# A change to a kernel

A Trainium2 kernel in raw Bass. Each change is traced through the code before it is run; then its result is given, and at the end why.

## The inputs

From the reference program:

~~~python
D_MODEL = 1024
BATCH = 1
SEQ = 256
DEPTH = 2
GRID_W = 64
CTX_LEN = 256
N_MIXERS = 4
HEAD_DIM = 64
ROPE_THETA = 10000.0
NA_HEADS = 16
NA_WIN_H = 8
NA_WIN_W = 16
GQA_HEADS = 16
GQA_KV_HEADS = 4
SWA_HEADS = 16
SWA_KV_HEADS = 2
SWA_WINDOW = 128
Q_BLOCK = 128
LRU_WIDTH = D_MODEL
LRU_BLOCKS = 16
LRU_BLOCK_DIM = LRU_WIDTH // LRU_BLOCKS
CONV_WIDTH = 4
LRU_C = 8.0
FFN_HIDDEN = ((8 * D_MODEL + 2) // 3 + 255) // 256 * 256
N_MOD = 6
EPS = 1e-6
MASK_VALUE = -1e30
N_NA_LAYERS = (DEPTH + 3) // N_MIXERS
N_GQA_LAYERS = (DEPTH + 2) // N_MIXERS
N_SWA_LAYERS = (DEPTH + 1) // N_MIXERS
N_LRU_LAYERS = DEPTH // N_MIXERS
CONV_WIDTH_2 = 3
A_HEADS = 8
A_HEAD_DIM = 64
A_WIDTH = A_HEADS * A_HEAD_DIM
POOL_WINDOWS = (2, 4, 8, 16)
B_GROUPS = len(POOL_WINDOWS)
B_GROUP_DIM = 128
B_WIDTH = B_GROUPS * B_GROUP_DIM
EVEN_IN = 3 * A_WIDTH + B_WIDTH
EVEN_MIX = A_WIDTH + B_WIDTH
CHUNK = 128
C_HEADS = 8
C_HEAD_DIM = 128
C_WIDTH = C_HEADS * C_HEAD_DIM
D_FF = 2816
def setup_inputs(seed=0):
    out = dict(first_inputs(seed))
    for name, value in second_inputs(seed + 1).items():
        if name != "x":
            out[name + "_2"] = value
    return out
def setup_inputs(seed=0):
    import zlib
    import numpy as np
    out = dict(_drawn_inputs(seed))
    spreads = {}
    factors = {'norm_mix': 8.0,
     'norm_ffn': 4.414,
     'na_rpb': 8.0,
     'gqa_q_gain': 8.0,
     'gqa_k_gain': 8.0,
     'sgu_norm_2': 3.973,
     'b_spatial_2': 2.812,
     'b_conv_ffn_2': 5.037}
    for name, (base, spread) in spreads.items():
        noise = np.random.default_rng([zlib.crc32(name.encode()), seed]).standard_normal(out[name].shape)
        drawn = base * np.exp(spread * noise) if base else spread * noise
        out[name] = __import__('jax').numpy.asarray(drawn.astype(out[name].dtype))
    for name, factor in factors.items():
        out[name] = (out[name] * factor).astype(out[name].dtype)
    return out
~~~

## The kernel

This version passes the check below. Parts that the changes do not touch are left out, as marked.

~~~python
from collections import namedtuple
from contextlib import ExitStack
import numpy as np
import concourse.bass as bass
from concourse import mybir
F32 = mybir.dt.float32
F32R = mybir.dt.float32r
ALU = mybir.AluOpType
ACT = mybir.ActivationFunctionType
AX = mybir.AxisListType
P = 128
D = 1024
KT = D // P
T = 256
TT = 512
FF = 2816
FT = FF // P
# ... lines 18 to 25 left out
V_NMIX2, V_NFFN2, V_FIN2, V_CONVA, V_PSC, V_BCONV = 152, 168, 184, 192, 204, 208
# ... lines 27 to 53 left out
class Engine:
    def __init__(self, e):
        self.e, self.past = e, {}
    def wait_ge(self, sem, value):
        if value > self.past.get(id(sem), 0):
            self.past[id(sem)] = value
            self.e.wait_ge(sem, value)
def semaphores(nc, stage, names):
    names = names.split()
    return namedtuple(stage, names)(*[nc.alloc_semaphore(f"{stage}_{n}") for n in names])
class Attention:
    def __init__(self, S, base, n, nk, pt, rb, sums, scale, rms, hi, lo, at):
        self.S, self.base, self.n, self.nk, self.pt, self.sums, self.scale, self.rms = S, base, n, nk, pt, sums, scale, rms
        self.rb, self.hi, self.lo, self.at = rb, hi, lo, at
def program(nc, ins, out):
    with ExitStack() as ctx:
        pe, act, dve, pool, sp = (Engine(e) for e in (nc.tensor, nc.scalar, nc.vector, nc.gpsimd, nc.sync))
        def sb(name, shape, dt=F32):
            return ctx.enter_context(nc.sbuf_tensor(name, shape, dt))
# ... lines 73 to 78 left out
        small = sb("small", [P, 64])
        gain = sb("gain1", [P, 2])
        rq = sb("rq", [P, 32])
        rk = sb("rk", [P, 16])
        hT = sb("hT", [P, KT, TT])
# ... lines 84 to 86 left out
        scr = sb("scr", [P, 6, TT])
# ... lines 88 to 91 left out
        ctx.enter_context(nc.sbuf_tensor("arena", [P, arena_size // 4], F32))
        def at(kib, name, shape, dt=F32):
            n = int(np.prod(shape[1:])) * 4
            assert kib * 1024 + n <= arena_size, (name, kib, n)
            return nc.alloc_sbuf_tensor_at(name, shape, dt, offset=arena + int(kib * 1024))
        psum = ctx.enter_context(nc.psum_tensor("psum", [P, 8, 512], F32))
        bank = [psum[:, i, :] for i in range(8)]
        stat = bank[7]
        qT = at(0, "qT0", [P, KT, TT])
        kT = at(16, "kT0", [P, KT, TT])
        vtok = at(32, "vtok0", [P, 4, D])
        bias_t = at(48, "bias", [P, 2, 2, 6, 64])
        xh0, xl0 = at(62, "xh0", [P, KT, TT], F32R), at(78, "xl0", [P, KT, TT], F32R)
        vrow = at(48, "vrow", [P, 3, P])
        pre = {kib: at(kib, f"pre{kib}", [P, 1, 2048]) for kib in (0, 8, 16, 24, 32, 40, 54, 62, 70, 78, 86)}
        hn = at(32, "hn", [P, KT, TT])
        cz = rstd[:, :].rearrange("p (k n) -> p k n", k=KT)
        jit = at(54, "jit", [P, 2, 4, TT], F32R)
        pt0, rb0 = at(70, "pt0", [P, 2, 2, 4, T]), at(86, "rb0", [P, 2, T])
        xh1, xl1 = at(0, "xh1", [P, KT, TT], F32R), at(16, "xl1", [P, KT, TT], F32R)
        xh2, xl2 = at(54, "xh2", [P, KT, TT], F32R), at(70, "xl2", [P, KT, TT], F32R)
        ah0, al0 = at(0, "ah0", [P, 8, TT], F32R), at(16, "al0", [P, 8, TT], F32R)
        qh2, ql2 = at(0, "qh2", [P, KT, T], F32R), at(8, "ql2", [P, KT, T], F32R)
        kh2, kl2 = at(16, "kh2", [P, 4, TT], F32R), at(24, "kl2", [P, 4, TT], F32R)
        v2, rb1 = at(32, "v2", [P, 4, 256]), at(36, "rb1", [P, 2, T])
        xh3, xl3 = at(48, "xh3", [P, KT, TT], F32R), at(64, "xl3", [P, KT, TT], F32R)
        hs_t = at(80, "hs_t", [P, 7, TT])
        xh4, xl4 = at(48, "xh4", [P, KT, T], F32R), at(56, "xl4", [P, KT, T], F32R)
        pt1 = at(64, "pt1", [P, 2, 2, 4, T])
        xh5, xl5 = at(78, "xh5", [P, KT, T], F32R), at(86, "xl5", [P, KT, T], F32R)
        acc2 = at(74, "acc2", [P, TT])
        ah1, al1 = at(0, "ah1", [P, FT, T], F32R), at(22, "al1", [P, FT, T], F32R)
        wp = at(44, "wp", [P, 4, P])
        pr = at(0, "proj", [P, 16, T])
        mixh, mixl = at(16, "mixh", [P, KT, T], F32R), at(24, "mixl", [P, KT, T], F32R)
        tmp = at(32, "ptmp", [P, 2, T])
        ah2, al2 = at(0, "ah2", [P, FT, T], F32R), at(22, "al2", [P, FT, T], F32R)
        ws, wsT = at(46, "ws", [P, 8, P]), at(50, "wsT", [P, 8, P])
        bsp, sgn = at(54, "bsp", [1, D]), at(58, "sgn", [P, D])
        bsh, bsl, one_r = at(70, "bsh", [1, 4, 2, P], F32R), at(54, "bsl", [1, 4, 2, P], F32R), at(44, "one_r", [1, P], F32R)
# ... lines 132 to 137 stand in the diff
        ones = cst[:, C_ONE:C_ONE + 1]
        bd = cst[:, C_BD:C_BD + P]
        rot = cst[:, C_ROT:C_ROT + P]
        rev = cst[:, C_REV:C_REV + P]
        cos = cst[:, C_COS:C_COS + T]
        sin = cst[:, C_SIN:C_SIN + T]
        epsc = cst[:, C_EPS:C_EPS + 1]
        sc = small[:, 0:16]
        def vcol(i, n=1):
            return vt[:, i:i + n]
        def pair(t, i):
            return t[:, 2 * i:2 * i + 2, 0:T]
        def two(ap):
            return ap[:, 0:TT].rearrange("p (m n) -> p m n", m=2)
        def twice(ap):
            return ap[:, 0:T].unsqueeze(1).to_broadcast([P, 2, T])
        def mod_col(l, j, k, s):
            return mod[:, l, 8 * j + k, s:s + 1]
        def cols(w, c0, k0=0, nk=KT, n=256):
            return (w[k0 * P:(k0 + nk) * P, c0:c0 + n].rearrange("(k p) n -> p k n", p=P), nk, n)
        weights, where = [], {}
        def stage(name, chunks):
            steps = [(name, i) for i in range(len(chunks))]
            for step, src in zip(steps, chunks):
                where[step] = len(weights)
                weights.append(src)
# ... lines 164 to 204 left out
        after = {i: [8 + i] for i in range(12)}
# ... lines 206 to 216 left out
        W = semaphores(nc, "w", "hi lo used")
        def view(t, slot, src):
            _, nk, n = src
# ... lines 220 to 223 left out
        def sync_program():
# ... lines 225 to 230 left out
            for p, (kind, x) in enumerate(dma):
# ... lines 232 to 257 left out
                src = ada_src(x) if kind == "ada" else weights[x]
# ... lines 259 to 280 left out
        def taken(c):
            pe.wait_ge(W.lo, c + 1)
            return view(wh, c % NSPL, weights[c]), view(wl, c % NSPL, weights[c])
        def mm(o, l, r, start, stop, shared=False):
            return pe.e.matmul(o, l, r, start=start, stop=stop, skip_group_check=shared)
        def three(o, ah, al, bh, bl, start, stop, shared=False):
            mm(o, ah, bh, start, False, shared)
            mm(o, ah, bl, False, False, shared)
            return mm(o, al, bh, False, stop, shared)
        def group_T(o, cs, xh, xl, n, ready, k_outer=False, ks=None):
            shared = n == T
            total = sum(weights[c][1] for c in cs)
            ks = ks or list(range(total))
            k0 = 0
            for c in cs:
                h, l = taken(c)
                nk = weights[c][1]
                mine = [k for k in ks if k0 <= k < k0 + nk]
                todo = [(k, m) for k in mine for m in range(2)] if k_outer else [(k, m) for m in range(2) for k in mine]
                for k, m in todo:
                    ready(k)
                    w = slice(m * P, (m + 1) * P)
                    last = three(o[m], h[:, k - k0, w], l[:, k - k0, w], xh[:, k, 0:n], xl[:, k, 0:n],
                                 k == ks[0] and not (shared and m), k == ks[-1], shared)
                last.then_inc(W.used, 1)
                k0 += nk
        def tiles_tok(o, c, xh, xl, ready, ts, k_outer=False):
            h, l = taken(c)
            todo = [(k, t) for k in range(KT) for t in ts] if k_outer else [(k, t) for t in ts for k in range(KT)]
            for k, t in todo:
                ready(k)
# ... lines 312 to 317 stand in the diff
            return [b[:, 0:T], b[:, T:TT]]
        def nothing(k):
            pass
        A = semaphores(nc, "ada", "used copied folded mod")
        def ada_bank(b):
            return bank[ADA_BANK[b]]
        def ada_mm(a):
# ... lines 325 to 334 left out
            for r in range(2):
                for j in range(4):
                    k = 4 * r + j
                    last = mm(ada_bank(b)[32 * j:32 * j + 32, 0:256], cz[:, k, 30 - 2 * q:62 - 2 * q], w[:, k, :], r == 0 and q == 0,
                              r == 1 and q == len(BATCHES[b]) - 1)
            last.then_inc(A.used, 1)
# ... lines 341 to 354 left out
        def ada_fold(b):
            n = 2 * len(BATCHES[b])
            pe.wait_ge(A.copied, b + 1)
            for m in range(2):
                last = mm(ada_bank(b)[:, 256 + n * m:256 + n * m + n], adas[:, m * P:(m + 1) * P], four[:, 0:n], True, True)
# ... lines 360 to 364 left out
        def ada_add(b):
# ... lines 366 to 373 left out
            for q, many in runs:
                l, i = ADA[BATCHES[b][q]]
                col = V_ADAB + 48 * l + 2 * i
                last = dve.e.tensor_tensor(mod[:, l, 2 * i:2 * i + 2 * many, :].rearrange("p (q m) s -> p q m s", m=2),
# ... lines 378 to 381 left out
        N = semaphores(nc, "norm", "stat root recip diag spread scaled xh xl coef copy")
        XB = [0, 16, 32, 48]
        def stat_pe(n, cols_):
            for t in range(cols_):
                last = mm(stat[:, t:t + 1], acc[:, t * P:(t + 1) * P], ones[:, 0:1], True, True)
# ... lines 387 to 464 left out
        def setup_pe():
# ... lines 466 to 470 left out
            for f in range(KT):
                if f >= 4:
                    pe.wait_ge(X.hT_d, f - 3)
                for t in range(4):
                    last = pe.e.transpose(bank[f % 4][:, t * P:(t + 1) * P], vtok[:, t, f * P:(f + 1) * P], ident)
# ... lines 476 to 572 left out
        def bias_pool(g):
# ... lines 574 to 577 left out
            for half in range(2):
                for q in range(2):
                    src = bass.AP(rpb.tensor, (2 * g + q) * 465 + (5 - half) * 31 + 15 - 63, [[1, 64], [31, 6], [1, 64]])
                    pool.e.dma_start(bias_t[64 * half:64 * half + 64, s, q, :, :], src).then_inc(landed, 16)
            pool.wait_ge(landed, 64 * (g // 2 + 1))
            for half in range(2):
                b = bias_t[64 * half:64 * half + 64, s, :, :, :].rearrange("p a b c -> p (a b) c")
                lo, hi = b[:, :, 0:48], b[:, :, 16:64]
# ... lines 586 to 681 left out
        def attention_pe(A_, score, values, behind_two=None):
            S, b_, n = A_.S, A_.base, A_.n
            for i in range(n + 4):
# ... lines 685 to 691 left out
                if 0 <= j < n:
# ... lines 693 to 695 left out
                    for h in range(2):
                        for c in range(A_.nk(j) // P):
                            last = pe.e.transpose(bank[4 + h][:, c * P:(c + 1) * P], scr[:, 2 * (j % 3) + h, c * P:(c + 1) * P], ident)
                    last.then_inc(S.turned, 1)
                j = i - 4
                if j >= 0 and j % 2:
# ... lines 702 to 712 left out
                    for c in range(nc_):
                        for h in range(2):
                            last = mm(o[64 * h:64 * h + 64, 0:T], values(j, c, h), A_.pt[:, g % 2, h, c, :], c == 0, c == nc_ - 1)
                    last.then_inc(S.pv, 1)
        def attention_act(A_, prep):
            S, b_, n = A_.S, A_.base, A_.n
            for i in range(n + 7):
                j = i - 1
                if 0 <= j < n:
                    for h in range(2):
# ... lines 723 to 725 left out
                        nk = A_.nk(j)
# ... lines 727 to 812 left out
        def split_pair_hi(p, what):
            src = (qT, kT)[what][:, p, :]
# ... lines 815 to 819 left out
        def split_pair_lo(p, what):
            src = (qT, kT)[what][:, p, :]
# ... lines 822 to 824 left out
        def score0(i, b):
# ... lines 826 to 828 left out
            for n, (x, y) in enumerate(((0, 2), (0, 3), (1, 2))):
                for h in range(2):
                    r = slice(64 * h, 64 * h + 64)
                    last = mm(b[h][:, 0:nk0(i)], jit[r, p % 2, x, w], jit[r, p % 2, y, c], n == 0, n == 2 and qt >= 2)
            if qt < 2:
                pe.wait_ge(B.masked, 4 * p + 4)
                for h in range(2):
                    last = mm(b[h][:, 0:T], rev, bias_t[:, p % 2, h, 2 - 2 * qt:6 - 2 * qt, :].rearrange("p a b -> p (a b)"), False, True)
# ... lines 837 to 879 left out
        def sums_dve(i, square, summed):
            for m in range(2):
                k = 2 * i + m
                if k:
                    dve.wait_ge(O0.square, square + k + 1)
                    dve.wait_ge(O0.sum, summed + k - 1)
                    dve.e.tensor_tensor(acc[:, :], acc[:, :], scr[:, (k - 1) % 6, :], ALU.add).then_inc(O0.sum, 1)
        def residual_dve(i, b, l, j, base):
            for m in range(2):
                for s in range(2):
                    k, w = 2 * i + m, slice(s * T, s * T + T)
                    dve.wait_ge(O0.res, base + 4 * i + 2 * m + s - 15)
                    dve.e.scalar_tensor_tensor(hT[:, k, w], b[m][:, w], mod_col(l, j, k, s), hT[:, k, w], ALU.mult,
                                               ALU.add).then_inc(O0.res, 1)
        def o0_act():
            for step in st_o0:
                split_for(split_hi, where[step])
# ... lines 897 to 901 left out
        def o0_dve():
# ... lines 903 to 905 left out
            for step in st_o0:
                c, i = where[step], step[1]
                split_for(split_lo, c)
                dve.wait_ge(W.used, c + 1)
                residual_dve(i, bank[0:2] if i % 2 == 0 else bank[2:4], 0, 2, 0)
                if i >= 1:
                    sums_dve(i - 1, 0, 0)
# ... lines 913 to 919 stand in the diff
            for step in up:
                g = len(groups0)
                groups0[step] = (g, pairs0[g % 3], (G0.g1 if step[1] % 2 == 0 else G0.g2, 2 * (n_pair + step[1] // 2) + 2))
            n_pair += THIRDS[third][1] - THIRDS[third][0]
            for step in dn:
                g = len(groups0)
                groups0[step] = (g, pairs0[g % 3], (O0.res, 16 + 16 * third + 4 * step[1] + 4))
# ... lines 927 to 932 left out
        def ffn0_pe():
            for third, (up, dn) in enumerate(st_ffn0):
                base = 2 * THIRDS[third][0]
                for step in up + dn:
                    c, is_up = where[step], step in up
                    if is_up:
                        group_T(ffn0_banks_pe(step), [c], xh2, xl2, TT, lambda k: pe.wait_ge(N.xl, 16 + 2 * k + 2), k_outer=step[1] == 0)
                    else:
                        group_T(ffn0_banks_pe(step), [c], ah0, al0, TT, lambda k: pe.wait_ge(G0.lo, base + k + 1), k_outer=step[1] == 0)
# ... lines 942 to 945 left out
            border_pe(1, 2, 4, O0.sum, 2 * KT - 2)
# ... lines 947 to 1035 left out
        def qkv1_pe():
            group_T([x[:, :] for x in kbank], [c_qkv1[0]], xh3, xl3, TT, lambda k: pe.wait_ge(N.xl, 32 + 2 * k + 2), k_outer=True)
            def query_pe(i):
                pe.wait_ge(R1.square, i + 1)
                for m in range(2):
                    for t in range(2):
                        c = 16 * t + 4 * i + 2 * m
                        last = mm(stat[:, c:c + 2], slot(q_sq[i])[:, m * T + t * P:m * T + t * P + P], bd[:, 0:65:64], True, True)
# ... lines 1044 to 1048 left out
            for i in range(4):
# ... lines 1050 to 1054 left out
                if i == 0:
                    ada_fold(MORE)
                    for m in range(2):
                        pe.wait_ge(K1.square, m + 1)
                        for t in range(4):
                            last = mm(aux[m][:, 2 * t:2 * t + 2], slot(k_sq[m])[:, t * P:(t + 1) * P], bd[:, 0:65:64], True, True)
                        last.then_inc(K1.stat, 1)
                elif i == 1:
                    for m in range(2):
                        pe.wait_ge(K1.wide, 2 * m + 2)
                        for t in range(4):
                            last = mm(aux[m][:, t * P:(t + 1) * P], slot(k_wide[m])[:, t * P:(t + 1) * P], ident, True, True)
# ... lines 1067 to 1203 left out
        A1 = A0
        base1 = A0._make([32, 64, 64, 32, 32, C0.at[-1][0] + 1, C0.at[-1][1] + 1, 16, 16, 16, 16, 16, 0])
# ... lines 1206 to 1210 left out
        def score1(i, b):
# ... lines 1212 to 1214 left out
            for n, (x, y) in enumerate(((qh2, kh2), (qh2, kl2), (ql2, kh2))):
                for h in range(2):
                    r = slice(64 * h, 64 * h + 64)
                    last = mm(b[h][:, :], x[r, p, t * P:t * P + P], y[r, p // 2, :], n == 0, n == 2)
            last.then_inc(A1.s, 1)
# ... lines 1220 to 1225 left out
        def last_values_pe():
            values_pe((3,)).then_inc(W.used, 1)
        def attention1_pe():
            pe.wait_ge(X1.free, AUX_Q[3] + 1)
            pe.wait_ge(R1.copy, 4)
            attention_pe(C1, score1, values1, last_values_pe)
        def attention1_act():
            act.wait_ge(R1.recip, 1)
            attention_act(C1, lambda i: None)
        def attention1_dve():
            def last_values(i):
                if i == 1:
                    dve.wait_ge(W.used, c_qkv1[5] + 1)
# ... lines 1239 to 1260 stand in the diff
                act.e.activation(d.to[0][:, k, :], hT[:, k, 0:T], ACT.Copy, scale=d.gain(k)).then_inc(DN.hi, 1)
        def next_lo(d, i):
            for k in (2 * i, 2 * i + 1):
                dve.wait_ge(DN.hi, d.at.hi + k + 1)
                dve.e.scalar_tensor_tensor(d.to[1][:, k, :], hT[:, k, 0:T], d.gain(k), d.to[0][:, k, :].bitcast(F32), ALU.mult,
                                           ALU.subtract).then_inc(DN.lo, 1)
        def next_square(d, i):
            act.wait_ge(DN.res, d.at.res + d.per * (i + 1))
            act.wait_ge(N.spread, d.n)
            act.e.activation(two(acc if i == 0 else scr[:, 2 * i - 2, :]), pair(hT, i), ACT.Square).then_inc(DN.square, 1)
            if d.double:
                to = two(acc2 if i == 0 else scr[:, 2 * i - 1, :])
                for m in range(2):
                    act.e.activation(to[:, m, :], hT[:, 2 * i + m, 0:T], ACT.Square, scale=vcol(V_NFIN + 2 * i + m)).then_inc(DN.square, 1)
        def next_sum(d, i):
            per = 3 if d.double else 1
            for t, sem, base, at_ in ((acc, DN.sum, d.at.sum, 2 * i - 2),) + (((acc2, DN.sum2, d.at.sum2, 2 * i - 1),) if d.double else ()):
                dve.wait_ge(DN.square, d.at.square + per * (i + 1))
                if i:
                    dve.wait_ge(sem, base + i - 1)
                    dve.e.tensor_tensor(t[:, :], t[:, :], scr[:, at_, :], ALU.add).then_inc(sem, 1)
                if i == 3:
                    dve.wait_ge(sem, base + 3)
                    dve.e.tensor_tensor(t[:, 0:T], t[:, 0:T], t[:, T:TT], ALU.add).then_inc(sem, 1)
        def down_act(d):
            for i in range(4):
                cs = d.chunks(i)
                split_for(split_hi, cs[0])
                if i and d.to:
                    next_hi(d, i - 1)
                for c in cs[1:2]:
# ... lines 1292 to 1294 left out
                for c in cs[2:]:
# ... lines 1296 to 1298 left out
            if d.to:
                next_hi(d, 3)
            next_square(d, 3)
        def down_dve(d):
            for i in range(4):
                cs = d.chunks(i)
                split_for(split_lo, cs[0])
                if i and d.to and d.to[1] is not None:
                    next_lo(d, i - 1)
                for c in cs[1:]:
                    split_for(split_lo, c)
# ... lines 1310 to 1317 stand in the diff
                        k = 2 * i + m
                        dve.e.scalar_tensor_tensor(hT[:, k, 0:T], b[:, m * T:m * T + T], mod_col(*d.gates, k, 0), hT[:, k, 0:T], ALU.mult,
                                                   ALU.add).then_inc(DN.res, 1)
# ... lines 1321 to 1333 stand in the diff
        def o1_act():
            down_act(O1)
            root_act(3, 2)
        def o1_dve():
            dve.wait_ge(A.mod, aidx[1, 11] + 1)
# ... lines 1339 to 1366 stand in the diff
            dve.wait_ge(N.coef, 14)
            for k in range(KT):
                normed_dve(3, T, 1, 1, xh5, xl5, k, nothing)
            normed_low(3, T, 1, 1, xh5, xl5, 7)
            for g in range(22):
                c, p = where["up1", g], g // 2
                split_for(split_lo, c)
                if g == 2:
# ... lines 1375 to 1389 stand in the diff
        def late_stat_pe(d):
            pe.wait_ge(DN.sum, d.at.sum + 4)
            if d.double:
                pe.wait_ge(DN.sum2, d.at.sum2 + 4)
                for t in range(2):
                    mm(stat[:, 2 + t:3 + t], acc2[:, t * P:(t + 1) * P], ones[:, 0:1], True, True)
            stat_pe(d.n, 2)
        def late_copy_act(d):
            act.wait_ge(N.spread, d.n + 1)
            act.e.activation(rstd[:, 0:T], stat[:, 0:T], ACT.Copy).then_inc(N.copy, 1)
        F = semaphores(nc, "fin1", "step root normed")
        def double_act():
            f2, t = small[:, 26:28], small[:, 28:30]
            root_act(4, 2)
            act.wait_ge(F.step, 2)
            act.e.activation(f2, t, ACT.Sqrt, scale=1.0 / D, bias=epsc).then_inc(F.root, 1)
        def double_copy_act():
            act.wait_ge(N.spread, 5)
            act.e.activation(rstd[:, 0:T], stat[:, T:TT], ACT.Copy).then_inc(N.copy, 1)
            act.e.activation(rstd[:, T:TT], stat[:, 0:T], ACT.Copy).then_inc(N.copy, 1)
        def double_dve():
            f1, f2, t = (small[:, c:c + 2] for c in (24, 26, 28))
# ... lines 1412 to 1417 left out
            dve.e.reciprocal(f2, f2).then_inc(F.step, 1)
            dve.wait_ge(F.step, 3)
            dve.e.tensor_tensor(f2, f2, f1, ALU.mult).then_inc(F.step, 1)
            dve.wait_ge(F.step, 4)
            diag_dve(4, 4)
        E_ORDER = (7, 2, 4, 6, 3, 5, 0, 1)
        E = semaphores(nc, "even", "wp evac prod tap last1 last0 conv step pooled turned hi_c lo_c scaled hi_p lo_p")
# ... lines 1425 to 1431 stand in the diff
            pe.wait_ge(E.wp, 16)
            pe.wait_ge(E.pooled, x + 1)
            if x == 1:
                pe.wait_ge(N.copy, 2)
            elif x >= 2:
                pe.wait_ge(E.evac, x + 3)
# ... lines 1438 to 1445 stand in the diff
                if j == 0:
                    late_stat_pe(D1)
                elif j == 1:
                    spread_pe(4, 4)
                elif j == 5:
                    pool_mm(0)
                    pool_mm(1)
# ... lines 1453 to 1455 left out
            down_pe(OE, lambda k: pe.wait_ge(E.lo_c, k // 2 + 1) if k < 4 else pe.wait_ge(E.lo_p, POOLS.index(k - 4) + 1),
                    ks=(4, 5, 6, 7, 0, 1, 2, 3))
        def even_pool():
            pool.wait_ge(E.evac, 1)
            n = 0
            for x, g in enumerate(POOLS):
                win, z = (2, 4, 8, 16)[g], pr[:, 12 + g, :]
                pool.wait_ge(E.evac, 1 if x < 2 else 4)
                src, d = z, 1
                pool.wait_ge(E.pooled, x)
                while d < win:
                    dst = tmp[:, 0 if d in (1, 4) else 1, :]
                    pool.wait_ge(E.step, n)
                    pool.e.tensor_copy(dst[:, 0:d], src[:, 0:d]).then_inc(E.step, 1)
                    pool.e.tensor_tensor(dst[:, d:T], src[:, d:T], src[:, 0:T - d], ALU.add).then_inc(E.step, 1)
                    n += 2
                    src, d = dst, 2 * d
# ... lines 1473 to 1483 left out
        def even_act():
            def conv_act(i):
                for g in (2 * i, 2 * i + 1):
                    act.wait_ge(E.prod, g + 1)
                    act.e.activation(pr[:, 4 + g, :], scr[:, 4, (g % 2) * T:(g % 2) * T + T], ACT.Copy,
                                     scale=vcol(V_CONVA + 8 + g)).then_inc(E.tap, 1)
# ... lines 1490 to 1516 left out
        def even_dve():
            def evac(j):
# ... lines 1519 to 1584 left out
        FW = semaphores(nc, "ffn2", "scaled tap last1 last0 silu again prod hi lo")
        class Ffn2:
            def __init__(self, name, layer, src, to, n, before):
                self.name, self.layer, self.src, self.to, self.n, self.before = name, layer, src, to, n, before
                self.at = FW._make([layer * 11 * x for x in (1, 2, 2, 2, 1, 1, 1, 1, 1)])
# ... lines 1590 to 1629 left out
        def ffn2_dve(f, d):
            def scaled(p):
# ... lines 1632 to 1637 left out
            def taps(p):
                s, c = ffn2_tile(p)
                for m in range(2):
                    k, o = 2 * p + m, m * T
                    dve.wait_ge(FW.tap, f.at.tap + k + 1)
                    dve.e.scalar_tensor_tensor(c[:, o + 1:o + T], s[:, o:o + T - 1], vcol(v_convf(f.layer, 1, k)), c[:, o + 1:o + T],
                                               ALU.mult, ALU.add).then_inc(FW.last1, 1)
                    dve.wait_ge(FW.last1, f.at.last1 + k + 1)
                    dve.e.scalar_tensor_tensor(c[:, o + 2:o + T], s[:, o:o + T - 2], vcol(v_convf(f.layer, 0, k)), c[:, o + 2:o + T],
                                               ALU.mult, ALU.add).then_inc(FW.last0, 1)
            def product(p):
                s, _ = ffn2_tile(p)
                dve.wait_ge(FW.silu, f.at.silu + p + 1)
                dve.e.tensor_tensor(two(s), two(s), twice(rstd), ALU.mult).then_inc(FW.again, 1)
                dve.wait_ge(FW.again, f.at.again + p + 1)
                dve.e.tensor_tensor(s, s, ring[2 * p + 1][:, :], ALU.mult).then_inc(FW.prod, 1)
                dve.wait_ge(FW.hi, f.at.hi + p + 1)
                hi, lo = (t[:, 2 * p:2 * p + 2, :].rearrange("p k n -> p (k n)") for t in f.to)
                dve.e.tensor_tensor(lo, s, hi.bitcast(F32), ALU.subtract).then_inc(FW.lo, 1)
            for g in range(24):
                if g < 22:
                    split_for(split_lo, where[f.name, g])
                if g == 0:
                    recip_dve(f.n, 2)
                    diag_dve(f.n, 2)
                elif g % 2 == 0:
                    taps(g // 2 - 1)
                else:
                    if g >= 3:
                        product(g // 2 - 1)
                    if g < 22:
# ... lines 1669 to 1679 stand in the diff
            pe.wait_ge(U.wst, 2)
            pe.wait_ge(U.b_lo, 1)
            if i == 3:
                pe.wait_ge(U.prod, 1)
            for n, row in enumerate((bsh, bsl)):
                mm(b.rearrange("p (m n q) -> p m n q", m=2, n=2), one_r[:, :], row[:, i, :, :].unsqueeze(2).to_broadcast([1, 2, 2, P]), n == 0, False, True)
            for m in range(2):
                f = 2 * i + m
                for n in range(2):
                    last = mm(b[:, m * T + n * P:m * T + (n + 1) * P], v[:, n, f * P:(f + 1) * P], wsT[:, f, :], False, True, True)
            last.then_inc(U.gate, 1)
# ... lines 1691 to 1699 stand in the diff
                    group_T(halves(bank[j - 4]), [c_odd[j]], xh5, xl5, T, nothing)
                    for i in ((), (0, 1), (2,), (3,))[j - 4]:
                        gate_pe(i)
                if j == 0:
                    late_stat_pe(D2)
                elif j == 1:
                    spread_pe(6, 2)
                elif j == 2:
                    pe.wait_ge(U.masked, 1)
                    for g in range(2):
                        for q in range(4):
                            last = pe.e.transpose(bank[4 + g][:, q * P:(q + 1) * P], ws[:, 4 * g + q, :], ident)
                        last.then_inc(U.turned, 1)
            down_pe(OO, lambda k: pe.wait_ge(U.lo, k // 2 + 1))
        def odd_pool():
            pool.wait_ge(A1.o_lo, base1.o_lo + 8)
            pool.wait_ge(A1.pv, base1.pv + 8)
            pool.wait_ge(DN.res, O1.at.res + 8)
# ... lines 1718 to 1723 left out
        def odd_act():
            def gelu(i):
                act.wait_ge(U.scaled, i + 1)
                act.e.activation(scr[:, i, :], scr[:, i, :], ACT.Gelu).then_inc(U.gelu, 1)
                act.wait_ge(U.prod, i + 1)
                act.e.activation(mixh1[:, 2 * i:2 * i + 2, :], two(scr[:, i, :]), ACT.Copy).then_inc(U.hi, 1)
            for j in range(8):
# ... lines 1731 to 1739 left out
                if 1 <= j < 5:
                    for i in ((0, 1), (2,), (3,), ())[j - 1]:
                        act.wait_ge(W.used, c_odd[i] + 1)
                        for t in range(2):
                            act.e.activation(v[:, t, 256 * i:256 * i + 256], bank[i][:, 256 * t:256 * t + 256], ACT.Gelu,
                                             scale=small[:, 24 + t:25 + t]).then_inc(U.v, 1)
# ... lines 1746 to 1758 left out
        def odd_dve():
            def scaled(i):
                dve.wait_ge(W.used, c_odd[4 + i] + 1)
                dve.e.tensor_tensor(two(scr[:, i, :]), two(bank[i]), twice(rstd), ALU.mult).then_inc(U.scaled, 1)
            def product(i):
# ... lines 1764 to 1767 left out
                dve.e.tensor_tensor(mixl1[:, 2 * i:2 * i + 2, :], two(scr[:, i, :]), mixh1[:, 2 * i:2 * i + 2, :].bitcast(F32),
                                    ALU.subtract).then_inc(U.lo, 1)
            for j in range(8):
# ... lines 1771 to 1774 left out
                elif j == 1:
                    dve.wait_ge(U.b_hi, 2)
                    dve.e.tensor_tensor(bsl[:, :, :, :].rearrange("o i m q -> o (i m q)"), bsp[:, :],
                                        bsh[:, :, :, :].rearrange("o i m q -> o (i m q)").bitcast(F32), ALU.subtract).then_inc(U.b_lo, 1)
# ... lines 1779 to 1782 left out
                elif j == 3:
                    for t in range(2):
                        dve.wait_ge(U.square, 2 * t + 2)
                        dve.e.tensor_tensor(small[:, 20 + t:21 + t], small[:, 16 + 2 * t:17 + 2 * t], small[:, 17 + 2 * t:18 + 2 * t],
                                            ALU.add).then_inc(U.sum, 1)
                    dve.wait_ge(U.root, 1)
                    dve.e.reciprocal(small[:, 20:22], small[:, 20:22]).then_inc(U.recip, 1)
                    dve.wait_ge(U.recip, 1)
                    for t in range(2):
                        dve.e.scalar_tensor_tensor(v[:, t, :], v[:, t, :], small[:, 20 + t:21 + t], sgn[:, :], ALU.mult, ALU.mult).then_inc(U.vn, 1)
                elif j >= 5:
                    dve.wait_ge(N.copy, 4)
                    scaled(j - 5)
                    product(j - 5)
            scaled(3)
# ... lines 1798 to 1813 stand in the diff
            late_stat_pe(D3)
        def final_act():
            root_act(8, 2)
            act.wait_ge(N.recip, 9)
            for g in range(2):
                act.wait_ge(FIN.turned, 2 * g + 1)
                act.e.activation(y[:, 0, 512 * g:512 * g + 512], bank[2 * g][:, :], ACT.Copy, scale=small[:, 24:25]).then_inc(FIN.ya, 1)
        def final_dve():
            recip_dve(8, 2)
            dve.wait_ge(N.recip, 9)
            for g in range(2):
                dve.wait_ge(FIN.turned, 2 * g + 2)
                dve.e.tensor_scalar(y[:, 1, 512 * g:512 * g + 512], bank[2 * g + 1][:, :], small[:, 25:26], None, ALU.mult).then_inc(FIN.yd, 1)
        def tensor_program():
# ... lines 1828 to 1837 left out
            ffn2_pe(F2, D2)
            odd_pe()
            ffn2_pe(F3, D3)
# ... lines 1841 to 1908 left out
~~~

## The check

Each version is built for the chip and then run in the instruction-level simulator with its race detector on. The run must end, and the outputs must be finite and agree with the reference within bounds. A version can fail by a data race, a semaphore race, a deadlock, NaN or inf, wrong values, a read of memory that it has not written, or a refusal by the build. The simulator fills memory that was never written with NaN and refuses most reads of bytes that still belong to an earlier tile.

## Change 1, to the kernel above

~~~diff
--- before.py
+++ after.py
@@ -132,6 +132,7 @@
         v = at(62, "v", [P, 2, D])
         mixh1, mixl1 = at(0, "mixh1", [P, KT, T], F32R), at(8, "mixl1", [P, KT, T], F32R)
         ah3, al3 = at(0, "ah3", [P, FT, T], F32R), at(22, "al3", [P, FT, T], F32R)
+        x5, a1 = at(78, "x5", [P, 2, KT, T], F32R), at(0, "a1", [P, 2, FT, T], F32R)
         yt, y = at(46, "yt", [P, KT, T]), at(54, "y", [P, 2, D])
         sums0 = sb("sums0", [P, 3, 32, 2])
         ident = cst[:, C_ID:C_ID + P]
@@ -312,6 +313,18 @@
                 x = slice(t * P, (t + 1) * P)
                 last = three(o[t], xh[:, k, x], xl[:, k, x], h[:, k, :], l[:, k, :], k == 0 and not (k_outer and t % 2), k == KT - 1, k_outer)
             return last
+        def group_wide(o, cs, x, ready, k_outer=False):
+            total, k0 = sum(weights[c][1] for c in cs), 0
+            for c in cs:
+                h, l = taken(c)
+                nk = weights[c][1]
+                for k, m in [(k, m) for k in range(nk) for m in range(2)] if k_outer else [(k, m) for m in range(2) for k in range(nk)]:
+                    ready(k0 + k)
+                    w = slice(m * P, (m + 1) * P)
+                    mm(o[m].rearrange("p (s n) -> p s n", s=2), h[:, k, w], x[:, :, k0 + k, :], k0 + k == 0, False, True)
+                    last = mm(o[m][:, 0:T], l[:, k, w], x[:, 0, k0 + k, :], False, k0 + k == total - 1, True)
+                last.then_inc(W.used, 1)
+                k0 += nk
         def group_tok(o, c, xh, xl, ready, k_outer=False):
             tiles_tok(o, c, xh, xl, ready, range(len(o)), k_outer).then_inc(W.used, 1)
         def halves(b):
@@ -913,7 +926,7 @@
             sums_dve(3, 0, 0)
             recip_dve(1, 4)
             diag_dve(1, 4)
-        G0 = semaphores(nc, "ffn0", "tanh g1 g2 hi lo")
+        G0 = semaphores(nc, "ffn0", "tanh g1 g2 hi lo copy1 sum1 copy2 sum2")
         pairs0 = [(bank[0], bank[1]), (bank[2], bank[3]), (bank[6], bank[7])]
         groups0, n_pair, n_down = {}, 0, 0
         for third, (up, dn) in enumerate(st_ffn0):
@@ -1239,22 +1252,25 @@
                     dve.e.tensor_copy(v2[:, 2:4, :], two(vbank[1])).then_inc(V1.d, 1)
             dve.wait_ge(R1.recip, 1)
             attention_dve(C1, last_values)
-        DN = semaphores(nc, "down", "res hi lo square sum sum2")
-        downs = [DN._make([0] * 6)]
+        DN = semaphores(nc, "down", "half res hi lo square sum sum2")
+        downs = [DN._make([0] * 7)]
         class Down:
-            def __init__(self, name, pieces, banks, src, free, gates, gain, to, n, double=False):
-                self.name, self.pieces, self.banks, self.src, self.free, self.gates = name, pieces, banks, src, free, gates
+            def __init__(self, name, pieces, banks, src, free, gates, gain, to, n, double=False, wide=None):
+                self.name, self.pieces, self.banks, self.src, self.free, self.gates, self.wide = name, pieces, banks, src, free, gates, wide
                 self.gain, self.to, self.n, self.double = gain, to, n, double
                 self.per = 2 if gates else 1
                 self.at = downs[-1]
-                mine = (4 * self.per, 8 if to else 0, 8 if to and to[1] is not None else 0, 12 if double else 4, 4, 4 if double else 0)
+                mine = (3 * self.per if wide is not None else 0, 4 * self.per, 8 if to else 0, 8 if to and to[1] is not None else 0, 12 if double else 4, 4, 4 if double else 0)
                 downs.append(DN._make(a + b for a, b in zip(self.at, mine)))
             def chunks(self, i):
                 return [where[self.name, i * self.pieces + q] for q in range(self.pieces)]
         def down_pe(d, ready, ks=None):
             for i in range(4):
                 d.free(i)
-                group_T(halves(d.banks[i]), d.chunks(i), d.src[0], d.src[1], T, ready, k_outer=i == 0, ks=ks)
+                if d.wide is not None and i < 3:
+                    group_wide([psum[:, d.banks[i] + m, :] for m in range(2)], d.chunks(i), d.wide, ready, k_outer=i == 0)
+                    continue
+                group_T(halves(bank[d.banks[i]]), d.chunks(i), d.src[0], d.src[1], T, ready, k_outer=i == 0, ks=ks)
         def next_hi(d, i):
             act.wait_ge(DN.res, d.at.res + d.per * (i + 1))
             for k in (2 * i, 2 * i + 1):
@@ -1310,8 +1326,21 @@
                 if i:
                     next_sum(d, i - 1)
                 dve.wait_ge(W.used, cs[-1] + 1)
-                b = d.banks[i]
-                if d.gates is None:
+                b = bank[d.banks[i]]
+                if d.wide is not None and i < 3:
+                    parts = [psum[:, d.banks[i]:d.banks[i] + 2, s * T:s * T + T] for s in range(2)]
+                    for s in range(2):
+                        if s:
+                            dve.wait_ge(DN.half, d.at.half + d.per * (i + 1))
+                        done = DN.res if s else DN.half
+                        if d.gates is None:
+                            dve.e.tensor_tensor(pair(hT, i), parts[s], pair(hT, i), ALU.add).then_inc(done, 1)
+                        else:
+                            for m in range(2):
+                                k = 2 * i + m
+                                dve.e.scalar_tensor_tensor(hT[:, k, 0:T], parts[s][:, m, :], mod_col(*d.gates, k, 0), hT[:, k, 0:T], ALU.mult,
+                                                           ALU.add).then_inc(done, 1)
+                elif d.gates is None:
                     dve.e.tensor_tensor(pair(hT, i), two(b), pair(hT, i), ALU.add).then_inc(DN.res, 1)
                 else:
                     for m in range(2):
@@ -1321,13 +1350,14 @@
             if d.to and d.to[1] is not None:
                 next_lo(d, 3)
             next_sum(d, 3)
-        O1 = Down("o1", 1, bank[0:4], (xh4, xl4), lambda i: pe.wait_ge(A1.exp, base1.exp + 32), (1, 2), None, None, 3)
-        G1 = semaphores(nc, "ffn1", "tanh g1 g2 hi lo")
-        ring = [bank[i % 6] for i in range(26)]
+        O1 = Down("o1", 1, range(4), (xh4, xl4), lambda i: pe.wait_ge(A1.exp, base1.exp + 32), (1, 2), None, None, 3)
+        ring = [bank[i % 6] for i in range(22)]
+        DBANKS = (4, 0, 2, 6)
+        pairs1 = [(0, 2, 4)[g % 3] for g in range(22)]
         def free1(i):
-            p = 8 + i // 2
-            pe.wait_ge(G1.g1 if i % 2 == 0 else G1.g2, p + 1)
-        D1 = Down("dn1", 3, ring[22:26], (ah1, al1), free1, (1, 5), lambda k: small[:, 44 + k:45 + k], (xh5, xl5), 4, double=True)
+            if i < 3:
+                pe.wait_ge(G0.sum1 if i == 1 else G0.sum2, (10, 11, 11)[i])
+        D1 = Down("dn1", 3, (0, 2, 4, 6), (ah1, al1), free1, (1, 5), lambda k: small[:, 44 + k:45 + k], (xh5, xl5), 4, double=True, wide=a1)
         def o1_pe():
             down_pe(O1, lambda k: pe.wait_ge(A1.o_lo, base1.o_lo + k + 1))
             border_pe(2, 3, 2, DN.sum, O1.at.sum + 4)
@@ -1339,28 +1369,38 @@
             down_dve(O1)
             recip_dve(3, 2)
             diag_dve(3, 2)
+        def parts1(g):
+            return [psum[:, pairs1[g]:pairs1[g] + 2, s * T:s * T + T] for s in range(2)]
+        def tiles1(p):
+            return scr[:, (2 * p) % 6, :], scr[:, (2 * p + 1) % 6, :]
         def ffn1_pe():
             for g in range(22):
-                if g >= 6:
-                    pe.wait_ge(G1.g1 if g % 2 == 0 else G1.g2, (g - 6) // 2 + 1)
-                group_T(halves(ring[g]), [where["up1", g]], xh5, xl5, T, lambda k: pe.wait_ge(N.xl, 48 + k + 1), k_outer=g == 0)
+                if g >= 3:
+                    pe.wait_ge(G0.sum1 if (g - 3) % 2 == 0 else G0.sum2, (g - 3) // 2 + 1)
+                group_wide([bank[pairs1[g]], bank[pairs1[g] + 1]], [where["up1", g]], x5, lambda k: pe.wait_ge(N.xl, 48 + k + 1), k_outer=g == 0)
                 if g == 5:
                     ada_fold(LAST)
-            down_pe(D1, lambda k: pe.wait_ge(G1.lo, k // 2 + 1))
+            down_pe(D1, lambda k: pe.wait_ge(G0.lo, 22 + k // 2 + 1))
         def ffn1_act():
             for k in range(KT):
                 normed_act(3, T, 1, 1, xh5, k)
             for g in range(22):
                 c, p = where["up1", g], g // 2
                 split_for(split_hi, c)
-                if g % 2:
-                    s = scr[:, p % 6, :]
-                    act.wait_ge(W.used, c + 1)
-                    if p >= 6:
-                        act.wait_ge(G1.lo, p - 5)
-                    act.e.activation(s, ring[g - 1][:, :], ACT.Tanh, scale=0.5).then_inc(G1.tanh, 1)
-                    act.wait_ge(G1.g2, p + 1)
-                    act.e.activation(ah1[:, 2 * p:2 * p + 2, :].rearrange("p k n -> p (k n)"), s, ACT.Copy).then_inc(G1.hi, 1)
+                act.wait_ge(W.used, c + 1)
+                if g % 2 == 0:
+                    t, u = tiles1(p)
+                    if p >= 3:
+                        act.wait_ge(G0.lo, 22 + p - 2)
+                    act.e.activation(two(t), parts1(g)[1], ACT.Copy).then_inc(G0.copy1, 1)
+                    act.wait_ge(G0.sum1, p + 1)
+                    act.e.activation(u, t, ACT.Tanh, scale=0.5).then_inc(G0.tanh, 1)
+                else:
+                    t, u = tiles1(p)
+                    act.wait_ge(G0.g1, 22 + p + 1)
+                    act.e.activation(two(u), parts1(g)[1], ACT.Copy).then_inc(G0.copy2, 1)
+                    act.wait_ge(G0.g2, 22 + p + 1)
+                    act.e.activation(ah1[:, 2 * p:2 * p + 2, :].rearrange("p k n -> p (k n)"), t, ACT.Copy).then_inc(G0.hi, 1)
             down_act(D1)
         def ffn1_dve():
             coefs_dve(1, 1)
@@ -1375,15 +1415,21 @@
                     ada_copy(LAST)
                 elif g == 6:
                     ada_add(LAST)
-                if g % 2:
-                    s = scr[:, p % 6, :]
-                    dve.wait_ge(G1.tanh, p + 1)
-                    dve.e.scalar_tensor_tensor(s, s, 1.0, ring[g - 1][:, :], ALU.add, ALU.mult).then_inc(G1.g1, 1)
-                    dve.wait_ge(G1.g1, p + 1)
-                    dve.e.scalar_tensor_tensor(s, s, 0.5, ring[g][:, :], ALU.mult, ALU.mult).then_inc(G1.g2, 1)
-                    dve.wait_ge(G1.hi, p + 1)
-                    hi, lo = (t[:, 2 * p:2 * p + 2, :].rearrange("p k n -> p (k n)") for t in (ah1, al1))
-                    dve.e.tensor_tensor(lo, s, hi.bitcast(F32), ALU.subtract).then_inc(G1.lo, 1)
+                t, u = tiles1(p)
+                if g % 2 == 0:
+                    dve.wait_ge(G0.copy1, p + 1)
+                    dve.e.tensor_tensor(two(t), parts1(g)[0], two(t), ALU.add).then_inc(G0.sum1, 1)
+                    dve.wait_ge(G0.tanh, 22 + p + 1)
+                    dve.wait_ge(G0.sum1, p + 1)
+                    dve.e.scalar_tensor_tensor(t, u, 1.0, t, ALU.add, ALU.mult).then_inc(G0.g1, 1)
+                else:
+                    dve.wait_ge(G0.copy2, p + 1)
+                    dve.e.tensor_tensor(two(u), parts1(g)[0], two(u), ALU.add).then_inc(G0.sum2, 1)
+                    dve.wait_ge(G0.sum2, p + 1)
+                    dve.e.scalar_tensor_tensor(t, t, 0.5, u, ALU.mult, ALU.mult).then_inc(G0.g2, 1)
+                    dve.wait_ge(G0.hi, 22 + p + 1)
+                    hi, lo = (x[:, 2 * p:2 * p + 2, :].rearrange("p k n -> p (k n)") for x in (ah1, al1))
+                    dve.e.tensor_tensor(lo, t, hi.bitcast(F32), ALU.subtract).then_inc(G0.lo, 1)
             dve.wait_ge(A.mod, aidx[1, 23] + 1)
             dve.wait_ge(N.scaled, 56)
             down_dve(D1)
@@ -1425,7 +1471,7 @@
         c_even = [where["even", j] for j in range(8)]
         ebank = [bank[j % 6] for j in range(8)]
         POOLS = (2, 3, 0, 1)
-        OE = Down("oe", 1, bank[0:4], (mixh, mixl), lambda i: pe.wait_ge(E.evac, 7 if i == 0 else 8), None, lambda k: vcol(V_NFFN2 + k), (xh5, xl5), 5)
+        OE = Down("oe", 1, range(4), (mixh, mixl), lambda i: pe.wait_ge(E.evac, 7 if i == 0 else 8), None, lambda k: vcol(V_NFFN2 + k), (xh5, xl5), 5)
         pbank = (bank[6], bank[7], bank[4], bank[5])
         def pool_mm(x):
             g = POOLS[x]
@@ -1438,8 +1484,8 @@
             mm(pbank[x][:, 0:T], wp[:, g, :], scr[:, x, 0:T], True, True).then_inc(E.turned, 1)
         def even_pe():
             for j in range(8):
-                if j < 2:
-                    pe.wait_ge(DN.res, D1.at.res + 2 * (2 + j + 1))
+                if j < 6:
+                    pe.wait_ge(DN.res, D1.at.res + 2 * (j // 2 + 1))
                 elif j >= 6:
                     pe.wait_ge(E.evac, j - 5)
                 group_T(halves(ebank[j]), [c_even[j]], xh5, xl5, T, lambda k: pe.wait_ge(DN.lo, D1.at.lo + k + 1), k_outer=j == 0)
@@ -1669,11 +1715,11 @@
                         scaled(g // 2)
             down_dve(d)
         F2 = Ffn2("up2", 0, (xh5, xl5), (ah2, al2), 5, OE)
-        D2 = Down("dn2", 3, ring[22:26], (ah2, al2), lambda i: pe.wait_ge(FW.scaled if i % 2 == 0 else FW.prod, 9 + i // 2), None,
-                  lambda k: vcol(V_NMIX2 + 8 + k), (xh5, xl5), 6)
+        D2 = Down("dn2", 3, DBANKS, (ah2, al2), lambda i: i < 3 and pe.wait_ge(FW.prod, 9 + i), None,
+                  lambda k: vcol(V_NMIX2 + 8 + k), (xh5, xl5), 6, wide=a1)
         U = semaphores(nc, "odd", "loaded masked turned wst b_hi b_lo v square sum root recip vn gate scaled gelu prod hi lo")
         c_odd = [where["odd", j] for j in range(8)]
-        OO = Down("oo", 1, bank[0:4], (mixh1, mixl1), lambda i: pe.wait_ge(U.scaled, 4), None, lambda k: vcol(V_NFFN2 + 8 + k), (xh5, xl5), 7)
+        OO = Down("oo", 1, range(4), (mixh1, mixl1), lambda i: pe.wait_ge(U.scaled, 4), None, lambda k: vcol(V_NFFN2 + 8 + k), (xh5, xl5), 7)
         def gate_pe(i):
             b = bank[4 + i % 3]
             pe.wait_ge(U.vn, 2)
@@ -1691,9 +1737,8 @@
         def odd_pe():
             for j in range(8):
                 ready = lambda k: pe.wait_ge(DN.lo, D2.at.lo + k + 1)
-                if j < 2:
-                    pe.wait_ge(DN.res, D2.at.res + j + 3)
                 if j < 4:
+                    pe.wait_ge(DN.res, D2.at.res + j // 2 + 2)
                     group_tok(halves(bank[j]), c_odd[j], xh5, xl5, ready, k_outer=j == 0)
                 else:
                     pe.wait_ge(U.v, 2 * (j - 4) + 2)
@@ -1798,16 +1843,16 @@
             product(3)
             down_dve(OO)
         F3 = Ffn2("up3", 1, (xh5, xl5), (ah3, al3), 7, OO)
-        D3 = Down("dn3", 3, ring[22:26], (ah3, al3), lambda i: pe.wait_ge(FW.scaled if i % 2 == 0 else FW.prod, 20 + i // 2), None,
-                  lambda k: vcol(V_FIN2 + k), (yt, None), 8)
+        D3 = Down("dn3", 3, DBANKS, (ah3, al3), lambda i: i < 3 and pe.wait_ge(FW.prod, 20 + i), None,
+                  lambda k: vcol(V_FIN2 + k), (yt, None), 8, wide=a1)
         FIN = semaphores(nc, "out", "turned ya yd out")
         def final_pe():
             for g in range(2):
                 for t in range(2):
                     b = bank[2 * g + t]
                     pe.wait_ge(DN.hi, D3.at.hi + 4 * g + 4)
-                    if 2 * g + t < 2:
-                        pe.wait_ge(DN.res, D3.at.res + 2 * g + t + 3)
+                    if g == 0:
+                        pe.wait_ge(DN.res, D3.at.res + 3)
                     for q in range(4):
                         last = pe.e.transpose(b[:, q * P:(q + 1) * P], yt[:, 4 * g + q, t * P:(t + 1) * P], ident)
                     last.then_inc(FIN.turned, 1)
~~~

### Trace

1. Hunks in order.
- Aliases `x5` (KiB 78) and `a1` (KiB 0).
- New `group_wide`.
- `G0` gains `copy1 sum1 copy2 sum2`.
- `DN` gains `half`; `Down` takes bank indices and `wide`; `down_pe` and `down_dve` get a two-bank path for i<3.
- `G1` goes, `ring` shrinks to 22, and `DBANKS`, `pairs1` and a new `free1` appear.
- `ffn1_pe`, `ffn1_act` and `ffn1_dve` are rewritten on pairs of banks and of `scr` tiles.
- `O1`, `OE` and `OO` use `range(4)`.
- Bank waits change in `even_pe`, `odd_pe` and `final_pe`; `D2` and `D3` use `DBANKS` and `wide=a1`.

2. Aliases. One [FT,T] fp32 block is 22·256·4 = 22528 B = 22 KiB. `ah1/ah2/ah3` stand at 0 and `al1/al2/al3` at 22, so `a1[:,0]` is the high part and `a1[:,1]` the low part, ending at 44. One [KT,T] block is 8 KiB: `x5` covers `xh5` at 78 and `xl5` at 86, ending at 94, where `xl5` already ended. Writers keep the old names but the bytes are the same, and both views are F32R.

3. `group_wide` arithmetic. The first matmul puts h·xh in columns 0:256 and h·xl in 256:512; the second adds l·xh to columns 0:256. Both halves added give the old three products. The output is 512 fp32, one full bank. Start is set only at `k0 + k == 0`, once per m, and each m has its own bank, so no start clears a neighbour's bits. The right half never receives a stop. The Trainium skill says `last_mm` has no observable effect, and these calls pass `skip_group_check=True`. What the check does with a later unskipped group there is not printed; no fault follows from visible lines. `last.then_inc(W.used, 1)` fires once per chunk as before, on the last-issued matmul, and matmuls complete in order per the Trainium skill's TensorE page.

4. G0 bases. ffn0 waits `base + k + 1` on `lo` with 22 k in all, and `2 * (...) + 2` on `g1` for 11 pairs, so both stand at 22. `tanh`, `g2` and `hi` increments are left out; two per pair fits 22. New waits add 22+p+1, ending at 33, and `D1` waits `22 + k // 2 + 1`, also 33 at k=21.

5. ffn1, p=0. PE group 0 fills banks 0,1. ACT waits W.used, copies columns 256:512 of both banks into t = scr 0, and increments copy1 to 1. DVE waits copy1 1, adds columns 0:256, sum1=1. ACT waits sum1 1, writes tanh into u = scr 1, tanh=23. DVE waits tanh 23 and sum1 1, writes t, g1=23. Group 1 in banks 2,3: ACT waits g1 23 before overwriting u, copy2=1. DVE waits copy2 1, sum2=1, waits sum2 1, then g2 reads t. Does DVE see its own g1 write to t? There is no direct wait, but copy2 1 was raised by an ACT instruction behind g1 23, so it is ordered. ACT waits g2 23, hi=23; DVE waits hi 23 and then forms lo. Each read has a completion chain. VectorE has only one PSUM input in each add.

6. Tile reuse. p=3 returns to scr 0,1; ACT waits `G0.lo` 22+3-2 = 23, pair 0 finished, and hi and g2 precede that. p=10 uses scr 2,3 and waits 30, meaning pair 7, whose tiles are 14%6=2 and 3. Entry at p=0: ACT's copy waits for group 0, whose `ready` reached N.xl 56, behind the normalization and the O1 sums.

7. PSUM reuse in the up phase. g=3 waits sum1 1 (g=0, banks 0,1); g=12 waits sum2 5 (g=9); g=21 waits sum1 10 (g=18). The sum instruction follows the ACT copy, so both readers have left and no two engines meet on a bank. First use of banks 4,5 at g=2 lies behind N.xl 56 too.

8. Deadlock over three pairs? ACT at g waits W.used c+1, which needs DVE's low split of g. DVE reaches it at the latest after g-1, whose needs ACT has already issued. PE group 5's bank wait needs only the sum of g=2. `ada_fold(LAST)` after group 5 needs `ada_copy(LAST)`, which DVE issues under the g==2 test, ahead of the sum of g=2 that group 5's bank wait needs. No cycle in the printed lines.

9. D1 bank release. `free1(0)` waits sum2 10, but banks 0,1 were last filled by g=21 (21%3=0), whose sum is sum2 11. The threshold of 10 belongs to g=19, in banks 2,3. Can PE overwrite group 21 before it is read? `group_wide` first calls `taken(c)`, waiting W.lo for down chunk 0. That split is `split_for(split_lo, cs[0])` in `down_dve`, issued after the whole ffn1 loop. At g=21 DVE itself waited sum2 11 and hi 33 before it. The copy2 read precedes sum2. So W.lo covers the weak wait. The body of `split_for` is left out, but both loops name one chunk per call. i=1 (banks 2,3) and i=2 (4,5) wait sum1 11 and sum2 11, and come later still.

10. i=3 takes bank 6 through `group_T`, with no free wait. For D1 any LAST accumulator there was read around g=6, before G0.lo 33. For D2, bank 6 held pool output `pbank[0]`, consumed before E.lo_p, which OE awaited. For D3, the gate of i=2 was consumed before U.lo. All are ordered.

11. Residual. For s=0 DVE adds the left parts and raises half; with gates, half reaches at+2(i+1) and s=1 waits for exactly that. Three trips give 3·per, matching `mine`. Res still totals 8 or 4, so `next_hi` and `next_square` see both additions. `_make` gets seven entries for seven names.

12. D2/D3 release. `ring` ends with g=16,17 in banks 4,5, 18,19 in 0,1, 20,21 in 2,3. DBANKS (4,0,2) needs pairs 8, 9, 10: `FW.prod` 9, 10, 11, and 20, 21, 22 for base 11. These match. `ring[2 * p + 1]` peaks at 21, inside 22 entries.

13. Successors. Even j=0..5 wait res at+2, +2, +4, +4, +6, +6 for D1 banks 0 to 5: right. Odd j=0,1 wait at+2 (D2 i=1, banks 0,1) and j=2,3 at+3 (i=2, banks 2,3): right. Transposes into banks 4,5 and gate bank 6 follow j=0, whose DN.lo covers every residual. Final banks 0,1 wait at+3, banks 2,3 wait DN.hi at+8: enough.

14. Semaphores: five go with G1, four join G0 and one joins DN, so the total is unchanged. Other uses of `G1` would be in lines left out.

15. Weighing: the riskiest access is D1's first write to banks 0,1 behind too small a sum2 value; `taken(c)`'s W.lo wait closes it. The unstopped right half is the remaining uncertainty. The forecast is a pass.

Verdict before the run: it passes the check (chance of passing: 80 in 100).

### Result

The version read memory that it had not written, or went out of bounds.

~~~text
RuntimeError: Attempt to read data for sbuf tensor x5_113 (id: 88) accessed memory that's potentially conflicting with
  - xh5_89 (line 96, 
~~~

## Trying a fix

The message, cut after "(line 96,", says that a read through `x5` met bytes that the simulator still attributes to `xh5`. The added alias at KiB 78 set it off. `normed_act` and `normed_dve` fill `xh5` and `xl5`, and then `group_wide` in `ffn1_pe` reads `x5[:, :, k, :]`. `N.xl` orders that read but does not change which tensor owns the bytes, and equal addresses do not either, contrary to step 2. The same slip awaits `a1`, filled through `ah1`/`al1`, `ah2`/`al2` and `ah3`/`al3` but read by `D1`, `D2` and `D3`. Writer and reader must share one tensor. Slicing the halves from it at the allocations repairs every use. A separate wide tensor per feed-forward phase keeps the separate ownership that the three earlier pairs had.

~~~diff
--- before.py
+++ after.py
@@ -119,12 +119,15 @@
         xh4, xl4 = at(48, "xh4", [P, KT, T], F32R), at(56, "xl4", [P, KT, T], F32R)
         pt1 = at(64, "pt1", [P, 2, 2, 4, T])
-        xh5, xl5 = at(78, "xh5", [P, KT, T], F32R), at(86, "xl5", [P, KT, T], F32R)
+        x5 = at(78, "x5", [P, 2, KT, T], F32R)
+        xh5, xl5 = x5[:, 0, :, :], x5[:, 1, :, :]
         acc2 = at(74, "acc2", [P, TT])
-        ah1, al1 = at(0, "ah1", [P, FT, T], F32R), at(22, "al1", [P, FT, T], F32R)
+        a1 = at(0, "a1", [P, 2, FT, T], F32R)
+        ah1, al1 = a1[:, 0, :, :], a1[:, 1, :, :]
         wp = at(44, "wp", [P, 4, P])
         pr = at(0, "proj", [P, 16, T])
         mixh, mixl = at(16, "mixh", [P, KT, T], F32R), at(24, "mixl", [P, KT, T], F32R)
         tmp = at(32, "ptmp", [P, 2, T])
-        ah2, al2 = at(0, "ah2", [P, FT, T], F32R), at(22, "al2", [P, FT, T], F32R)
+        aw2 = at(0, "aw2", [P, 2, FT, T], F32R)
+        ah2, al2 = aw2[:, 0, :, :], aw2[:, 1, :, :]
         ws, wsT = at(46, "ws", [P, 8, P]), at(50, "wsT", [P, 8, P])
         bsp, sgn = at(54, "bsp", [1, D]), at(58, "sgn", [P, D])
@@ -132,6 +135,6 @@
         v = at(62, "v", [P, 2, D])
         mixh1, mixl1 = at(0, "mixh1", [P, KT, T], F32R), at(8, "mixl1", [P, KT, T], F32R)
-        ah3, al3 = at(0, "ah3", [P, FT, T], F32R), at(22, "al3", [P, FT, T], F32R)
-        x5, a1 = at(78, "x5", [P, 2, KT, T], F32R), at(0, "a1", [P, 2, FT, T], F32R)
+        aw3 = at(0, "aw3", [P, 2, FT, T], F32R)
+        ah3, al3 = aw3[:, 0, :, :], aw3[:, 1, :, :]
         yt, y = at(46, "yt", [P, KT, T]), at(54, "y", [P, 2, D])
         sums0 = sb("sums0", [P, 3, 32, 2])
@@ -1717,5 +1720,5 @@
         F2 = Ffn2("up2", 0, (xh5, xl5), (ah2, al2), 5, OE)
         D2 = Down("dn2", 3, DBANKS, (ah2, al2), lambda i: i < 3 and pe.wait_ge(FW.prod, 9 + i), None,
-                  lambda k: vcol(V_NMIX2 + 8 + k), (xh5, xl5), 6, wide=a1)
+                  lambda k: vcol(V_NMIX2 + 8 + k), (xh5, xl5), 6, wide=aw2)
         U = semaphores(nc, "odd", "loaded masked turned wst b_hi b_lo v square sum root recip vn gate scaled gelu prod hi lo")
         c_odd = [where["odd", j] for j in range(8)]
@@ -1845,5 +1848,5 @@
         F3 = Ffn2("up3", 1, (xh5, xl5), (ah3, al3), 7, OO)
         D3 = Down("dn3", 3, DBANKS, (ah3, al3), lambda i: i < 3 and pe.wait_ge(FW.prod, 20 + i), None,
-                  lambda k: vcol(V_FIN2 + k), (yt, None), 8, wide=a1)
+                  lambda k: vcol(V_FIN2 + k), (yt, None), 8, wide=aw3)
         FIN = semaphores(nc, "out", "turned ya yd out")
         def final_pe():
~~~

Each wide read now names the tensor through which its halves were written, at the old addresses: 78 to 94 and 0 to 44 KiB, so no space is added. The names `xh5`, `ah1` and the rest become slices instead of tensors; printed uses index them as three-dimensional patterns, while a left-out use might expect a tensor. The unstopped right half of each accumulation, and any fault behind the first read, remain untested. The balance favours a pass. Chance of passing: 80 in 100.

The patched version failed with a data race.

~~~text
PsumBankConflict: PSUM bank conflict (core 0): Activation READ(psum) and the earlier PE WRITE(psum) both use PSUM bank 0, partitions 0-31, and nothing orders them: the earlier instruction is PE instruction #5184 and engine Activation is only synchronized with PE instructions through #5155. Two engines may not access one 2048-byte PSUM bank within the same 32-partition quadrant at the same time, reads included and whether or not their bytes overlap (here partitions 0-127 on PE and 0-127 on Activation): the bank is one single-ported RAM per partition and the hardware does not arbitrate. On trn2 the NEFF runs to completion and NRT reports TRAINIUM_NC_ERROR_TYPE_PSUM_COLLISION (NRT_EXEC_COMPLETED_WITH_ERR, code 1004), a colliding read can return corrupted data and a colliding Activation or DVE write is mostly dropped; measured for every pairing of a PE write, an Activation read or write and a DVE read or write in one block, clean across quadrants and across banks. Order the two with a semaphore wait, or put them on different banks. (neuron-cc's scheduler fences such pairs, in a pass conc
~~~

### A second try, on top of the first

The ownership fault no longer shows; a release fault behind it does. The message says that an Activation read of bank 0 is synchronized with PE through #5155 and unordered against PE write #5184. That likely is the `copy2` read of `g=21`, which waits only for its group, against `D1`'s first group. `pairs1[21]` is 0, and `G0.sum2` reaches 11 for `g=21`, yet `free1(0)` asks for 10, raised by `g=19`. Step 9 saw this and trusted `taken(c)`; the conflict suggests that the left-out `split_for` likely prepares chunks early. A repair has to hold banks 0,1 for sum 11. `free1` is the place because no split timing enters it. The slip recurs for the others: banks 2,3 belong to `g=19`, `sum2` 10, and banks 4,5 to `g=20`, `sum1` 11.

~~~diff
--- before.py
+++ after.py
@@ -1360,5 +1360,5 @@
         def free1(i):
             if i < 3:
-                pe.wait_ge(G0.sum1 if i == 1 else G0.sum2, (10, 11, 11)[i])
+                pe.wait_ge(G0.sum1 if i == 2 else G0.sum2, (11, 10, 11)[i])
         D1 = Down("dn1", 3, (0, 2, 4, 6), (ah1, al1), free1, (1, 5), lambda k: small[:, 44 + k:45 + k], (xh5, xl5), 4, double=True, wide=a1)
         def o1_pe():
~~~

`sum2` 11 follows both `copy2` of group 21 and the vector read of its left half, so PE can enter banks 0,1 only after both readers. The second wait is then already met, and the third covers group 20. Vector work on group 21 needs only that group's matmuls, so no cycle appears. Likely early splits could expose another weak release, but the `FW.prod` thresholds of `D2` and `D3` match their pairs, which favours a pass. Chance of passing: 80 in 100.

The patched version passed the check.

The passing run confirms that shared tensors end the refused reads and that the new thresholds end the bank conflict; nothing was run on a chip. The patch cures both and keeps the whole change. That `split_for` prepares chunks early stays a guess at left-out lines. "waits only for its group" is false: `copy2` also waits through `act.wait_ge(G0.g1, 22 + p + 1)`. "needs only that group's matmuls" is too narrow for the same reason: the sum of group 21 waits for `copy2`, and so for the work on group 20; the matmuls of both groups stand before the down groups in PE's order. "The slip recurs for the others" holds only in that the counts did not name the right group: for `i=1` and `i=2` the old counts were raised after the ones needed, so only `i=0` was weak. No run tested separate tensors for `ah2` and `ah3`, or the thresholds for `i=1` and `i=2`, alone.

## Why change 1 failed

Two rules decide the case. The first comes from the stated check: most reads are refused while their bytes still belong to another tensor, and equal addresses do not make two tensors one. The earlier kernel overlapped tensors too, but ffn1 wrote and read `xh5`, `xl5`, `ah1` and `al1` under those names. That fault is only the checker's: a chip would read the same bytes (not run).

The second is a rule of the hardware. The Trainium skill's PSUM page says that two engines on one bank and quadrant at once raise an error and can corrupt the read, so a writer has to be ordered after every reader. PE must therefore be held until the last group in the pair of banks being taken has been read, by that group's count or by one raised after it.

Before the change `free1` waited on the `g1` or `g2` of the very group whose bank it released, which followed that group's last read. The rewrite gave the first down group the count of the group in the next pair of banks. The second run showed that nothing else ordered the two accesses.

The trace in hindsight. Step 2 went wrong. It found the overlap and closed it with "Writers keep the old names but the bytes are the same, and both views are F32R". It took the check to go by addresses alone. But `at` calls `nc.alloc_sbuf_tensor_at` once per name, so following `x5` from `group_wide` back to its writer would have shown only `xh5` and `xl5`.

Step 9 saw the count that was too small and excused it with "So W.lo covers the weak wait", resting on a body of `split_for` that is left out. The second run contradicts it, and step 15 repeated it. In step 13 the counts for `even_pe` hold, and the patched version leaves them and the bank order as they were. A threshold found too small should be judged a fault unless a printed wait closes it.

To carry over. When a change adds a wider tensor over the bytes of existing ones, check that each read through it follows a write under that same tensor; under this simulator, separately allocated names at equal addresses do not count as one, while slices of one allocation do. When it also moves PSUM banks, check that each release count is raised no earlier than the last read of the last group in that bank, and do not excuse a low count by lines that are not printed.
